# A change to a kernel

A Trainium2 kernel in raw Bass. Each change is traced through the code before it is run; then its result is given, and at the end why.

## The inputs

From the reference program:

~~~python
D_MODEL = 2048
BATCH = 1
SEQ = 512
DEPTH = 1
GRID_W = 64
CTX_LEN = 256
D_MIX = D_MODEL
D_FOURIER = D_MIX // 2
N_FOURIER_GROUPS = 4
FOURIER_GROUP = D_FOURIER // N_FOURIER_GROUPS
D_LRU = D_MIX - D_FOURIER
N_LRU_HEADS = 8
LRU_HEAD = D_LRU // N_LRU_HEADS
LRU_CONV = 4
LRU_C = 8.0
D_FF = 5632
FFN_CONV = 3
N_MOD = 6
EPS = 1e-6
POS_BASE = 10000.0
kernel_name = "hybrid_fourier_rglru_dit_block"
_drawn_inputs = setup_inputs
def setup_inputs(seed: int = 0) -> dict:
    key = jax.random.key(seed)
    ks = jax.random.split(key, 32)
    f32 = jnp.float32
    nrm = lambda k, shape, s: jax.random.normal(k, shape, f32) * s
    u = jax.random.uniform(ks[16], (DEPTH, 2, D_LRU), f32, 0.9, 0.999)
    a_base = u ** (1.0 / LRU_C)
    lam = jnp.log(a_base) - jnp.log1p(-a_base)
    return {
        "x": nrm(ks[0], (BATCH, SEQ, D_MODEL), 1.0),
        "c": nrm(ks[1], (BATCH, D_MODEL), 1.0),
        "ctx": nrm(ks[2], (BATCH, CTX_LEN, D_MODEL), 1.0),
        "c_ctx": nrm(ks[3], (D_MODEL,), 1.0),
        "w_ada": nrm(ks[4], (DEPTH, D_MODEL, N_MOD * D_MODEL), 0.5 * D_MODEL ** -0.5),
        "b_ada": nrm(ks[5], (DEPTH, N_MOD * D_MODEL), 0.01),
        "g_mix_pre": 1.0 + nrm(ks[6], (DEPTH, D_MODEL), 0.02),
        "g_mix_post": 1.0 + nrm(ks[7], (DEPTH, D_MODEL), 0.02),
        "g_ffn_pre": 1.0 + nrm(ks[8], (DEPTH, D_MODEL), 0.02),
        "g_ffn_post": 1.0 + nrm(ks[9], (DEPTH, D_MODEL), 0.02),
        "w_in": nrm(ks[10], (DEPTH, D_MODEL, D_FOURIER + 2 * D_LRU), D_MODEL ** -0.5),
        "conv_lru_w": nrm(ks[11], (DEPTH, LRU_CONV, D_LRU), LRU_CONV ** -0.5),
        "conv_lru_b": nrm(ks[12], (DEPTH, D_LRU), 0.01),
        "w_rec_gate": nrm(ks[13], (DEPTH, 2, N_LRU_HEADS, LRU_HEAD, LRU_HEAD), LRU_HEAD ** -0.5),
        "b_rec_gate": nrm(ks[14], (DEPTH, 2, D_LRU), 0.01),
        "w_in_gate": nrm(ks[15], (DEPTH, 2, N_LRU_HEADS, LRU_HEAD, LRU_HEAD), LRU_HEAD ** -0.5),
        "b_in_gate": nrm(ks[17], (DEPTH, 2, D_LRU), 0.01),
        "lru_lambda": lam,
        "w_fourier": nrm(ks[18], (DEPTH, N_FOURIER_GROUPS, FOURIER_GROUP, FOURIER_GROUP), FOURIER_GROUP ** -0.5),
        "b_fourier": nrm(ks[19], (DEPTH, D_FOURIER), 0.01),
        "w_out": nrm(ks[20], (DEPTH, D_MIX, D_MODEL), D_MIX ** -0.5),
        "w_up": nrm(ks[21], (DEPTH, D_MODEL, 2 * D_FF), D_MODEL ** -0.5),
        "conv_ffn_w": nrm(ks[22], (DEPTH, FFN_CONV, 2 * D_FF), FFN_CONV ** -0.5),
        "conv_ffn_b": nrm(ks[23], (DEPTH, 2 * D_FF), 0.01),
        "w_down": nrm(ks[24], (DEPTH, D_FF, D_MODEL), D_FF ** -0.5),
    }
def setup_inputs(seed=0):
    import zlib
    import numpy as np
    out = dict(_drawn_inputs(seed))
    spreads = {}
    factors = {'ctx': 5.817,
     'b_ada': 4.136,
     'g_mix_pre': 7.998,
     'g_mix_post': 8.0,
     'g_ffn_pre': 24.392,
     'g_ffn_post': 31.977,
     'conv_lru_b': 8.0,
     'b_rec_gate': 64.0,
     'b_in_gate': 64.0,
     'b_fourier': 64.0,
     'conv_ffn_b': 49.079}
    for name, (base, spread) in spreads.items():
        noise = np.random.default_rng([zlib.crc32(name.encode()), seed]).standard_normal(out[name].shape)
        drawn = base * np.exp(spread * noise) if base else spread * noise
        out[name] = __import__('jax').numpy.asarray(drawn.astype(out[name].dtype))
    for name, factor in factors.items():
        out[name] = (out[name] * factor).astype(out[name].dtype)
    return out
~~~

## The kernel

This version passes the check below. Parts that the changes do not touch are left out, as marked.

~~~python
from contextlib import ExitStack
import numpy as np
import concourse.bass as bass
from concourse import mybir
F32 = mybir.dt.float32
F32R = mybir.dt.float32r
ALU = mybir.AluOpType
ACT = mybir.ActivationFunctionType
ds = bass.ds
P = 128
D = 2048
KT = D // P
L = 512
# ... lines 14 to 31 left out
OUT_H = {}
for _m in range(4):
    OUT_H[_m] = (UF[-1] + 2 + _m, UF[-1] + 6 + _m)
for _m in range(4, KT):
    OUT_H[_m] = (UF[-1] + 10 + 2 * (_m - 4), UF[-1] + 11 + 2 * (_m - 4))
FIRST = 3
UP, DOWN = {}, {}
_n = OUT_H[KT - 1][1] + 1
FFN0 = _n
# ... lines 41 to 53 left out
H = L // 2
# ... lines 55 to 66 left out
LAST = [(_m, 0, L) for _m in range(4)] + [(_m, 0, H) for _m in range(4, KT)] + [(_m, H, L) for _m in range(4, KT)]
SPLIT = KT
DOWN_TILE = {DOWN[_c] + _u: KT * _c + 2 * _u + 2 for _c in range(NCH) for _u in range(KT // 2)}
COUNT = {}
for _n in range(UNITS):
    COUNT[_n] = _n + 1 - sum(_d <= _n for _d in DOWN_TILE)
AFTER_OUT = {0: (), 1: (), 2: (OUT_H[4][1],), 3: OUT_H[5]}
# ... lines 74 to 80 stand in the diff
ASLOTS = 3
ACOL = 1024
COLS = (0, 1, 2, 4, 3, 6, 7)
STRIPS = 5
EARLY = 8
STRIPS_AT = {OUT_H[4][1]: (0, 1)}
for _i in range(2, EARLY):
    STRIPS_AT[OUT_H[_i + 5][0]] = (_i,)
FFN_ADA = 5
ADA_RING = []
for _q in range(len(COLS) * KT):
# ... lines 92 to 98 stand in the diff
ADA_FREE = (0, 1, 2, 0, 3, 5, 6)
SUM_AFTER = {7: 2, 11: 3}
TAKE_AT = {8: 2, 12: 3}
ADA_OUT = (0, 0, 1, 2, 3, 3, 3, 4, 4, 4, 4, 3, 3, 3, 2, 0)
# ... lines 103 to 107 left out
for _name, _n in (("ones", P), ("ident", P), ("pick", 4), ("quarters", 4), ("cond", 2 * KT), ("b_ada", 6 * KT), ("g_mix_pre", KT), ("g_mix_post", KT),
# ... lines 109 to 120 left out
class Chain:
    def __init__(self, eng, sem):
        self.eng, self.sem, self.k = eng, sem, 0
    def step(self, ins):
        ins.then_inc(self.sem, 1)
# ... lines 126 to 128 left out
def build(nc, x1_d, x_t, ctx_t, par_d, late_d, stream, ada0, adabg, gates_d, tabs_d, wf_d, out_t):
    ctx = ExitStack()
    with ctx:
        def sem(name):
            return ctx.enter_context(nc.semaphore(name))
# ... lines 134 to 141 left out
        mod_x = sbuf(ctx, "mod_x", [P, 6 * KT])
# ... lines 143 to 148 left out
        late_raw, h_hi = twice(ctx, "late_raw", "h_hi", [P, KT, L])
        x0, h_lo = twice(ctx, "x0", "h_lo", [P, KT, L])
# ... lines 151 to 158 left out
        def tile(t, k, a=0, b=L):
            return t[:, ds(k * L + a, b - a)]
        ones, ident, pick, quarters = pcol("ones"), pcol("ident"), pcol("pick"), pcol("quarters")
        gain_x, gain_c, gain_y, gain_f, gain_d = (gain[:, KT * i:KT * i + KT] for i in range(5))
# ... lines 163 to 209 left out
        with ExitStack() as s:
            x1 = sbuf(s, "x1", [P, KT, L])
        t_raw, t_lo = twice(fin, "t_raw", "t_lo", [P, 4, 3 * H])
        t_hi = sbuf(fin, "t_hi", [P, 4, 3 * H], F32R)
# ... lines 214 to 216 left out
        acc = sbuf(fin, "acc", [P, KT * L])
        with ExitStack() as s:
            late_par = sbuf(s, "late_par", [P, NLATE])
            sq1 = sbuf(s, "sq1", [P, 2, L])
            ss1 = sbuf(s, "ss1", [P, L])
            ss_z = sbuf(s, "ss_z", [P, L])
# ... lines 223 to 240 left out
        def hi_unit(n):
# ... lines 242 to 244 left out
            return h_hi[:, 2 * i:2 * i + 2, :].rearrange("p k l -> p (k l)")
        def lo_unit(n):
# ... lines 247 to 249 left out
            return h_lo[:, 2 * i:2 * i + 2, :].rearrange("p k l -> p (k l)")
        def sums_of(n):
            if WSUM[n]:
                return sums1_raw[:, :], sums1_hi[:, :], sums1_lo[:, :]
# ... lines 254 to 259 stand in the diff
            return ada_raw0[:, :] if s == 0 else ada_raw12[:, s - 1, :]
        def sq_home(k):
            if k % 6 < 2:
                return sq0[:, k % 6, :]
            home = ada_raw0 if k % 6 < 4 else ada_acc0
# ... lines 265 to 267 left out
        def strip_raw(i):
            if i < EARLY:
                return acc[:, ds((12 + 2 * (i % 2)) * L, 2 * L)]
# ... lines 271 to 275 left out
        bank = [ctx.enter_context(nc.psum_tensor(f"bank{i}", [P, 512], F32)) for i in range(8)]
# ... lines 277 to 292 left out
        x_posed, sq_done, sq_added = sem("x_posed"), sem("sq_done"), sem("sq_added")
# ... lines 294 to 298 left out
        xz_added, diag_made, spread = sem("xz_added"), sem("diag_made"), sem("spread")
# ... lines 300 to 318 left out
        yc_rounded, yc_ready, y_copied = sem("yc_rounded"), sem("yc_ready"), sem("y_copied")
        h2_pre, h2_rounded, h2_ready = (sem(n) for n in ("h2_pre", "h2_rounded", "h2_ready"))
# ... lines 321 to 345 left out
        OUT_BANK = (0, 1, 3, 4)
# ... lines 347 to 349 left out
        def _(sp):
            def load_unit(n):
                if n >= UNITS - KEPT:
                    sp.wait_ge(*used(DOWN[NCH - 1] - 1))
                elif BEFORE[n] >= 0:
                    sp.wait_ge(*used(BEFORE[n]))
                sp.dma_start(raw_unit(n), stream[n]).then_inc(raw_sem(n)[0], 16)
            def load_a0(u):
                if u >= A0SLOTS:
                    sp.wait_ge(a0_used, u - A0SLOTS + 1)
                sp.dma_start(ada0_raw[:, u % A0SLOTS, :], ada0[u]).then_inc(a0_in[u % A0SLOTS], 16)
            sp.dma_start(x0[:, 0:4, :], x_t[:, 0:4, :]).then_inc(x_in[0], 16)
            sp.dma_start(pos0[:, :], late_d[:, NCONV:NLATE]).then_inc(pos_in, 16)
            sp.dma_start(par[:, :], par_d).then_inc(par_in, 16)
            for i in range(1, 4):
                sp.dma_start(x0[:, 4 * i:4 * i + 4, :], x_t[:, 4 * i:4 * i + 4, :]).then_inc(x_in[i], 16)
            for i in range(2):
                sp.dma_start(c0[:, 8 * i:8 * i + 8, :], ctx_t[:, 8 * i:8 * i + 8, :]).then_inc(c_in[i], 16)
# ... lines 368 to 373 left out
            for h in range(HEADS):
                if h > 0:
                    sp.wait_ge(gates_done, 2 * h)
                sp.dma_start(g_raw[:, :], gates_d[h]).then_inc(gate_in, 16)
                for n in range(SLOT0 + 4 * h + 4, SLOT0 + 4 * h + 8):
                    load_unit(n)
            def load_strip(i):
                if i > 1:
                    sp.wait_ge(strip_used, i - 1)
                sp.dma_start(strip_raw(i), adabg[STRIPS * KT + i]).then_inc(strip_in[i % 2], 16)
            def load_late_strips():
                sp.wait_ge(*used(OUT_H[KT - 1][1]))
                for i, half_of in enumerate((x0, late_raw)):
                    at = STRIPS * KT + EARLY + 4 * i
                    sp.dma_start(half_of[:, KT // 2:KT, :].rearrange("p (i k) l -> p i (k l)", k=2),
                                 adabg[at:at + 4].rearrange("i p c -> p i c")).then_inc(strip_late[i], 16)
            for n in range(SLOT0 + 4 * HEADS + 4, UNITS):
                load_unit(n)
                if n in STRIPS_AT:
                    if n == OUT_H[4][1]:
                        sp.wait_ge(yc_ready, KT)
                    for i in STRIPS_AT[n]:
                        load_strip(i)
                if n == FFN0 + 3:
# ... lines 398 to 404 stand in the diff
                sp.dma_start(half_of[:, KT // 2:KT, :], x1_d[:, 8 * i:8 * i + 8, :]).then_inc(x1_in_again, 16)
            for i in range(2 * KT):
                k, at = i % KT, i // KT * H
                if i < KT:
                    sp.wait_ge(out_pool, i + 1)
                else:
                    sp.wait_ge(out_ready, i - KT + 1)
                sp.dma_start(out_t[:, k, at:at + H], x1_back(k)[:, at:at + H]).then_inc(stored, 16)
            sp.wait_ge(stored, 16 * 2 * KT)
        @block.gpsimd
        def _(pool):
# ... lines 416 to 445 left out
            for i in range(4):
                pool.dma_start(x1[:, 4 * i:4 * i + 4, :], x_t[:, 4 * i:4 * i + 4, :]).then_inc(x1_in[i], 16)
# ... lines 448 to 450 left out
            for k in range(KT):
                pool.wait_ge(tail_scaled, k + 1)
                x = x1_back(k)[:, 0:H]
                nc.gpsimd.tensor_tensor(x, x, tile(acc, k, 0, H), ALU.add).then_inc(out_pool, 1)
        @block.scalar
        def _(act):
# ... lines 457 to 468 left out
            def square(dst, src, n, fewer=0):
                if n > 1:
                    act.wait_ge(sq_added, n - 1 + fewer)
                a.activation(dst, src, ACT.Square).then_inc(sq_done, 1)
            def std(b, rms):
                a.activation(rms, b[:, 0:rms.shape[-1]], ACT.Sqrt, bias=eps[:, :], scale=1.0 / D).then_inc(std_done, 1)
# ... lines 475 to 481 left out
            for k in range(KT):
                act.wait_ge(x_posed, k // 4 + 1)
                if k >= 12:
                    act.wait_ge(sq_added, 8 + 2 * ((k - 12) // 2))
                elif k >= 6:
                    act.wait_ge(sq_added, k - 5)
                a.activation(sq_home(k), x0[:, k, :], ACT.Square).then_inc(sq_done, 1)
            def square_c(k):
# ... lines 490 to 493 left out
                elif k > 1:
                    act.wait_ge(sq_added, KT - 2)
# ... lines 496 to 498 left out
            act.wait_ge(sq_added, KT)
# ... lines 500 to 510 left out
            def round_h(c):
                for k in range(2 * c, 2 * c + 2):
                    act.wait_ge(h_pre, 2 * k + 1)
                    a.activation(h_hi[:, k, :], x0[:, k, :], ACT.Identity, bias=mod_x[:, k:k + 1]).then_inc(h_rounded, 1)
                    act.wait_ge(h_pre, 2 * k + 2)
                    a.activation(hc_hi[:, k, :], c0[:, k, :], ACT.Identity, bias=mod_c[:, k:k + 1]).then_inc(h_rounded, 1)
# ... lines 517 to 527 left out
            def seeds(h):
                taps, bias = pcol("lru_conv_w", h * 4 + 2, 1), pcol("lru_conv_b", h, 1)
# ... lines 530 to 533 left out
                a.activation(xc[:, h % 2, C:C + L], bx[:, :], ACT.Identity, bias=bias, scale=taps).then_inc(xc_seed, 1)
                a.activation(xc[:, h % 2, 0:C], bc[:, 0:C], ACT.Identity, bias=bias, scale=taps).then_inc(xc_seed, 1)
            def sigmoids(h, d):
# ... lines 537 to 543 left out
                a.activation(lru_i[:, d, 0:C], bank[7][:, C:2 * C], ACT.Sigmoid, bias=bi).then_inc(gates_read, 1)
# ... lines 545 to 620 left out
            def round_yc(n):
# ... lines 622 to 624 left out
                a.activation(h_hi[:, n, :], src, ACT.Copy).then_inc(yc_rounded, 1)
# ... lines 626 to 678 left out
            def out_tile(m):
                act.wait_ge(*used(OUT_H[m][1]))
                b = bank[OUT_BANK[m % 4]]
                if m == KT - 1:
                    a.activation(tile(acc, m), b[:, :], ACT.Copy).then_inc(y_copied, 1)
                square(sq1[:, 0, :], b[:, :], KT + 2 * m)
                if m > 0:
                    act.wait_ge(sq_added, KT + 2 * m)
                a.activation(sq1[:, 1, :], b[:, :], ACT.Square, scale=gain_y[:, m:m + 1]).then_inc(sq_done, 1)
                if m < KT - 1:
                    a.activation(tile(acc, m), b[:, :], ACT.Copy).then_inc(y_copied, 1)
            act.wait_ge(yc_ready, KT)
            act.wait_ge(z_scale, 1)
            for m in range(KT):
                out_tile(m)
                hi(*AFTER_OUT[m])
            act.wait_ge(sums_y, 1)
            a.activation(tot[:, 4:8], bank[7][:, 0:4], ACT.Sqrt, bias=eps[:, :], scale=1.0 / D).then_inc(std_done, 1)
            act.wait_ge(x1_total, 1)
            a.activation(tot[:, 12:16], tot[:, 8:12], ACT.Sqrt, bias=eps[:, :], scale=1.0 / D).then_inc(std_done, 1)
# ... lines 699 to 706 stand in the diff
                    a.activation(ada_acc1[:, 0:2 * P], bank[2][:, 0:2 * P], ACT.Copy).then_inc(strip_copied, 1)
            def seed(src, dst, at, done):
                a.activation(dst, src, ACT.Identity, bias=lcol(late_par, "ffn_conv_b", at, 1),
                             scale=lcol(late_par, "ffn_conv_w", at * 3 + 1, 1)).then_inc(done, 1)
# ... lines 711 to 720 left out
            def seeds_of(n):
                if n > 1:
                    act.wait_ge(ffn_split, n - 1)
                if n < CH:
                    b = UP_BANK(n)
                    gate, value = bank[b[0]][:, :], bank[b[1]][:, :]
                    act.wait_ge(*used(FFN0 + 3 * FIRST + n if n < FIRST else UP[0, n] + 3))
# ... lines 728 to 739 left out
            for n in range(FIRST):
                u = FFN0 + 3 * FIRST + n
# ... lines 742 to 750 left out
            a.activation(first_of_two(h_hi[:, KT // 2:KT, :]), first_of_two(acc[:, KT // 2 * L:KT * L].rearrange("p (k l) -> p k l", l=L)),
# ... lines 752 to 755 left out
            def copy_first(n):
                act.wait_ge(*used(UP[n // CH, n % CH] + 2))
                act.wait_ge(conv_v, n)
                a.activation(up_sum[:, 0:H], bank[UP_BANK(n)[2]][:, 0:H], ACT.Copy).then_inc(first_copied, 1)
# ... lines 760 to 776 left out
            def tail_root(half):
                act.wait_ge(totals, half + 1)
                a.activation(tot[:, 2 * half:2 * half + 2], bank[4 + half][:, 0:2], ACT.Sqrt, bias=eps[:, :], scale=1.0 / D).then_inc(std_done, 1)
# ... lines 780 to 794 left out
        def _(pe):
# ... lines 796 to 803 left out
            for k in range(6):
                pe.wait_ge(sq_done, k + 1)
                t.matmul(bank[0][:, :], ones, sq_home(k), start=k == 0, stop=False).then_inc(sq_added, 1)
            for i in range(5):
                pe.wait_ge(sq_paired, i + 1)
                t.matmul(bank[0][:, :], ones, sq_home(7 + 2 * i), start=False, stop=i == 4).then_inc(sq_added, 2)
# ... lines 810 to 826 left out
            def add_c(k):
                pe.wait_ge(csq_done, k + 1)
                t.matmul(bank[1][:, 0:C], ones, csq_home(k), start=k == 0, stop=k == KT - 1).then_inc(csq_added, 1)
# ... lines 830 to 882 left out
            def half(out, n, which):
                pe.wait_ge(lo_done, n + 1)
                for j in range(8):
                    k = 8 * which + j
                    mm = three(out, *block_of(n, j), h_hi[:, k, :], h_lo[:, k, :], k == 0, k == KT - 1)
                mm.then_inc(unit_used, 1)
# ... lines 889 to 1013 left out
            def out_rest(*ks):
                for k in ks:
                    pe.wait_ge(yc_ready, k + 1)
                for m in range(4):
                    n = OUT_H[m][1]
                    pe.wait_ge(lo_done, n + 1)
                    for k in ks:
                        mm = three(bank[OUT_BANK[m]][:, :], *block_of(n, k - 8), h_hi[:, k, :], h_lo[:, k, :], False, k == KT - 1)
# ... lines 1022 to 1061 left out
                    mm = t.matmul(bank[2][32 * q:32 * q + 1, 0:256], csil[:, 2 * i:2 * i + 1], strip_raw(i)[:, 256 * q:256 * q + 256],
                                  start=i == 0, stop=i == KT - 1, tile_position=(0, 32 * q))
                mm.then_inc(strip_used, 1)
            def turn_strips():
                pe.wait_ge(strip_copied, 1)
# ... lines 1067 to 1092 stand in the diff
            token_sums(sq1[:, 1, :], bank[1], False, True).then_inc(sums_z, 1)
            pe.wait_ge(xz_added, KT)
            token_sums(ss_xz, bank[6], True, True).then_inc(sums_xz, 1)
# ... lines 1096 to 1103 stand in the diff
                    k = 4 * kg + j
                    pe.wait_ge(h2_ready, k + 1)
                    for pair in pairs:
                        b = UP_BANK(pair)
                        for i in range(2):
                            mm = three(bank[b[i]][:, :], *block_of(FFN0 + FIRST * kg + pair, 4 * i + j), h_hi[:, k, :], h_lo[:, k, :],
# ... lines 1110 to 1125 left out
            def four_tiles(n, kg, b, first, last):
                pe.wait_ge(lo_done, n + 1)
                for j in range(4):
                    k = 4 * kg + j
                    for i in range(2):
                        mm = three(bank[b[i]][:, :], *block_of(n, 4 * i + j), h_hi[:, k, :], h_lo[:, k, :], k == first, k == last)
                mm.then_inc(unit_used, 1)
            def seven_products(n, w, b):
# ... lines 1134 to 1141 left out
                for ab in range(2):
                    q = 2 * w + ab
                    k = KT // 2 + 2 * q
                    b11, b21 = ((h_hi[:, i, 0:H], h_lo[:, i, 0:H]) for i in (k, k + 1))
                    b22 = h_hi[:, k + 1, H:L], h_lo[:, k + 1, H:L]
                    t4 = t_hi[:, q, 2 * H:3 * H], t_lo[:, q, 2 * H:3 * H]
                    product(common[:, 0:H], block_of(n, ab), b11, q == 0, False)
# ... lines 1149 to 1191 left out
            for i, kg in enumerate((2, 3, 0, 1)):
# ... lines 1193 to 1199 left out
            def last_down(i, ks):
                m, a0, a1 = LAST[i]
                for k in ks:
                    mm = three(bank[m % 4][:, 0:a1 - a0], *block_of(DOWN[c] + m // 2, CH * (m % 2) + k), act_hi[:, k, a0:a1],
                               act_lo[:, k, a0:a1], k == 0, k == CH - 1)
                if k == CH - 1:
                    mm.then_inc(down_done, 1)
            def tail_totals(half):
                pe.wait_ge(sq_added, 3 * KT - 2 + (len(LAST) if half else SPLIT))
                for j in range(2):
                    at = half * H + P * j
# ... lines 1211 to 1217 stand in the diff
            for i in range(4):
                pe.wait_ge(lo_done, DOWN[c] + i // 2 + 1)
                last_down(i, range(CH - 1))
            pe.wait_ge(ffn_split, FT)
# ... lines 1222 to 1235 left out
        def _(dve):
            chain = Chain(dve, dve_chain)
            v = nc.vector
            def lo(*units):
                for n in units:
                    dve.wait_ge(hi_done, n + 1)
                    if n in WSUM:
                        v.tensor_tensor(lo_unit(n), raw_unit(n), hi_unit(n).bitcast(F32), ALU.subtract)
                        raw, high, low = sums_of(n)
                        v.tensor_tensor(low, raw, high.bitcast(F32), ALU.subtract).then_inc(lo_done, 1)
                    else:
                        v.tensor_tensor(lo_unit(n), raw_unit(n), hi_unit(n).bitcast(F32), ALU.subtract).then_inc(lo_done, 1)
            def add_square(ss, sq, n, first=False, fewer=0):
                dve.wait_ge(sq_done, n + 1)
                if first:
                    v.tensor_copy(ss, sq).then_inc(sq_added, 1)
                else:
                    dve.wait_ge(sq_added, n + fewer)
                    v.tensor_tensor(ss, ss, sq, ALU.add).then_inc(sq_added, 1)
# ... lines 1255 to 1259 left out
            def eat_ada(blocks):
                nonlocal eaten
                for _i in range(blocks):
# ... lines 1263 to 1266 left out
                    dst, scale = ada_acc(n), csil[:, 2 * k:2 * k + 1]
                    if k == 0:
                        if ADA_FREE[n]:
                            dve.wait_ge(ada_summed, ADA_FREE[n])
                        v.tensor_scalar(dst, ada_raw(s), scale, None, ALU.mult).then_inc(ada_eaten, 1)
                    else:
                        dve.wait_ge(ada_eaten, q)
                        v.scalar_tensor_tensor(dst, ada_raw(s), scale, dst, ALU.mult, ALU.add).then_inc(ada_eaten, 1)
                    eaten += 1
            def take_ada(n, b, col=0):
                dve.wait_ge(ada_summed, n + 1)
                at = 2 * KT + 8 * COLS[n]
                v.tensor_tensor(mod_x[:, at:at + 8], b[:, col:col + 8], pcol("b_ada", at, 8), ALU.add).then_inc(ada_read, 1)
# ... lines 1280 to 1298 left out
            def modulate(c):
# ... lines 1300 to 1309 left out
                for k in range(2 * c, 2 * c + 3):
# ... lines 1311 to 1315 left out
                    if k > 2 * c:
# ... lines 1317 to 1320 left out
                        v.scalar_tensor_tensor(hc_lo[:, j, :], c0[:, j, :], mod_c[:, j:j + 1], hc_hi[:, j, :].bitcast(F32),
                                               ALU.add, ALU.subtract).then_inc(h_ready, 1)
# ... lines 1323 to 1346 left out
            def convolve(h):
                bx, bc = ux_bank(h)
                dve.wait_ge(xc_seed, 2 * h + 2)
                for tap, off in ((0, -2), (1, -1), (3, 1)):
                    w = pcol("lru_conv_w", h * 4 + tap, 1)
                    for b, at, n in ((bx, C, L), (bc, 0, C)):
                        first, last = max(0, -off), min(n, n - off)
                        dst = xc[:, h % 2, at + first:at + last]
                        if tap:
                            chain.wait()
                        ins = v.scalar_tensor_tensor(dst, b[:, first + off:last + off], w, dst, ALU.mult, ALU.add)
                        if tap == 3 and at == 0:
                            ins.then_inc(xc_done, 1)
# ... lines 1360 to 1373 left out
            def finish_head(h):
                for d in range(2):
# ... lines 1376 to 1379 left out
                    if d == 0:
                        ins = v.tensor_tensor_scan(lru_u[:, d, :], lru_r[:, d, :], lru_i[:, d, :], 0.0, ALU.mult, ALU.add)
                    else:
# ... lines 1383 to 1386 left out
                        ins = v.tensor_tensor_scan(o, a, b, lru_u[:, d, 0:1], ALU.mult, ALU.add)
                    ins.then_inc(scan_done, 1)
# ... lines 1389 to 1393 left out
            def split_chan():
                dve.wait_ge(chan_hi_done, 1)
                v.tensor_tensor(chan_lo[:, :, :], chan_raw[:, :, :], chan_hi[:, :, :].bitcast(F32), ALU.subtract).then_inc(chan_lo_done, 1)
            def split_tok():
                dve.wait_ge(tok_hi_done, 1)
                v.tensor_tensor(tok_lo[:, :, :], tok_raw[:, :, :], tok_hi[:, :, :].bitcast(F32), ALU.subtract).then_inc(tok_lo_done, 1)
            def split_wf(g):
                dve.wait_ge(wf_hi_done, g + 1)
                v.tensor_tensor(wf_lo[:, :, :], wf_raw[:, :, :], wf_hi[:, :, :].bitcast(F32), ALU.subtract).then_inc(wf_lo_done, 1)
# ... lines 1403 to 1405 left out
            def fourier_input(n):
# ... lines 1407 to 1418 left out
                v.tensor_tensor(eo_lo[:, t, :, :], eo[:, :, :], eo_hi[:, t, :, :].bitcast(F32), ALU.subtract).then_inc(eo_split, 1)
            def split_m(g):
                for t in range(2):
                    dve.wait_ge(m_rounded, g * 2 + t + 1)
                    v.tensor_tensor(m_lo[:, t, :], bank[M_BANK[t]][:, :], m_hi[:, t, :].bitcast(F32), ALU.subtract).then_inc(m_split, 1)
            def split_p(g):
                for t in range(2):
                    dve.wait_ge(p_rounded, g * 2 + t + 1)
                    v.tensor_tensor(p_lo[:, t, :], bank[P_BANK[t]][:, :], p_hi[:, t, :].bitcast(F32), ALU.subtract).then_inc(p_split, 1)
            def read_nyq(g):
# ... lines 1429 to 1436 left out
                bias = pcol("b_fourier", g * 2, 2)
# ... lines 1438 to 1458 left out
            def split_yc(*tiles):
                for n in tiles:
                    src = tile(y_lru, n) if n < HEADS else tile(y_four, n - HEADS)
                    dve.wait_ge(yc_rounded, n + 1)
                    v.tensor_tensor(h_lo[:, n, :], src, h_hi[:, n, :].bitcast(F32), ALU.subtract).then_inc(yc_ready, 1)
# ... lines 1464 to 1466 left out
            for h in range(HEADS):
                n0 = SLOT0 + 4 * h
                dve.wait_ge(xc_round, h + 1)
                v.tensor_tensor(xc_lo[:, :], xc[:, h % 2, :], xc_hi[:, :].bitcast(F32), ALU.subtract).then_inc(xc_split, 1)
# ... lines 1471 to 1474 left out
                v.tensor_tensor(g_lo[:, :], g_raw[:, :], g_hi[:, :].bitcast(F32), ALU.subtract).then_inc(gate_lo, 1)
# ... lines 1476 to 1532 left out
            v.tensor_tensor(gain_y, mod_x[:, 2 * KT:3 * KT], pcol("g_mix_post"), ALU.mult).then_inc(z_scale, 1)
# ... lines 1534 to 1550 left out
            def place(i):
                dve.wait_ge(x1_in[i // 2], 16)
                v.tensor_tensor(*positions(x1, late_par, 2 * i, 2), ALU.add).then_inc(x_posed, 1)
            def cross(k):
                dve.wait_ge(y_copied, k + 1)
                dve.wait_ge(x_posed, 4 + k // 2 + 1)
                if k == 0:
                    v.scalar_tensor_tensor(ss_xz[:, :], tile(acc, k), gain_y[:, k:k + 1], x1[:, k, :],
                                           ALU.mult, ALU.mult).then_inc(xz_added, 1)
                else:
                    dve.wait_ge(xz_added, k)
                    chain.step(v.scalar_tensor_tensor(prod[:, :], tile(acc, k), gain_y[:, k:k + 1], x1[:, k, :], ALU.mult, ALU.mult))
# ... lines 1563 to 1566 left out
            for m in range(KT - 1):
                n = KT + 2 * m
                add_square(ss1[:, :], sq1[:, 0, :], n, first=m == 0)
                add_square(ss_z[:, :], sq1[:, 1, :], n + 1, first=m == 0)
                lo(*AFTER_OUT[m][:2])
# ... lines 1572 to 1578 left out
                lo(*AFTER_OUT[m][2:])
                if m in TAKE_AT:
                    take_ada(TAKE_AT[m], bank[5])
            dve.wait_ge(y_copied, KT)
            dve.wait_ge(x_posed, 12)
            dve.wait_ge(xz_added, KT - 1)
            chain.step(v.scalar_tensor_tensor(prod[:, :], tile(acc, KT - 1), gain_y[:, KT - 1:KT], x1[:, KT - 1, :], ALU.mult, ALU.mult))
            chain.wait()
            v.tensor_tensor(ss_xz[:, :], ss_xz[:, :], prod[:, :], ALU.add).then_inc(xz_added, 1)
            dve.wait_ge(ada_read, FFN_ADA - 1)
# ... lines 1589 to 1599 stand in the diff
            dve.wait_ge(sums_xz, 1)
            dve.wait_ge(sums_z, 1)
            chain.step(v.tensor_tensor(q, r1, bank[1][:, 0:4], ALU.mult))
            chain.wait()
# ... lines 1604 to 1606 left out
            chain.wait()
            v.tensor_tensor(q, q, tot[:, 0:4], ALU.add).then_inc(x1_total, 1)
            def residual(k):
                chain.step(v.scalar_tensor_tensor(tile(acc, k), tile(acc, k), gain_y[:, k:k + 1], bank[5][:, :], ALU.mult, ALU.mult))
# ... lines 1611 to 1620 stand in the diff
                turned_cols = bank[7][:, 8:16].rearrange("p (j q) -> p q j", j=2)
                new = mod_x[:, at:at + 8].rearrange("p (q j) -> p q j", j=2)
                bias = pcol("b_ada", at, 8).rearrange("p (q j) -> p q j", j=2)
                v.tensor_tensor(new, turned_cols, bias, ALU.add).then_inc(strip_read, 1)
                dve.wait_ge(strip_read, 1)
                chain.step(v.scalar_tensor_tensor(gain_f[:, half_k:KT], mod_x[:, at:at + 8], 1.0, pcol("g_ffn_pre", half_k, half_k),
                                                  ALU.add, ALU.mult))
            for k in range(KT):
                if k == 5:
# ... lines 1630 to 1642 stand in the diff
                                                  ALU.mult, ALU.add))
                chain.wait()
                v.scalar_tensor_tensor(dst[:, 0:L - 1], b[:, 1:L], lcol(late_par, "ffn_conv_w", at * 3 + 2, 1), dst[:, 0:L - 1],
                                       ALU.mult, ALU.add).then_inc(done, 1)
            def split_act(n, q):
                dve.wait_ge(ffn_round, n + 1)
                v.tensor_tensor(act_lo[:, q, :], cg[:, q % 2, :], act_hi[:, q, :].bitcast(F32), ALU.subtract).then_inc(ffn_split, 1)
            shifts = mod_x[:, 3 * KT + KT // 2:4 * KT]
            apart = small[:, 0:4]
            by_two = shifts.rearrange("p (q two) -> p q two", two=2)
            chain.step(v.tensor_tensor(apart, by_two[:, :, 1], by_two[:, :, 0], ALU.subtract))
            chain.wait()
            dve.wait_ge(x1_kept, 16 * 4)
            for q in range(4):
                k = KT // 2 + 2 * q
                a1, a2, b1, b2 = tile(acc, k, 0, H), tile(acc, k, H, L), tile(acc, k + 1, 0, H), tile(acc, k + 1, H, L)
                shift = shifts[:, 2 * q + 1:2 * q + 2]
                t2, t3, t4 = (t_raw[:, q, i * H:i * H + H] for i in range(3))
                chain.step(v.scalar_tensor_tensor(t3, b2, apart[:, q:q + 1], a2, ALU.add, ALU.subtract))
                chain.wait()
                chain.step(v.tensor_tensor(a2, a2, a1, ALU.subtract))
                chain.wait()
                chain.step(v.scalar_tensor_tensor(t2, b2, shift, a2, ALU.add, ALU.subtract))
                chain.wait()
                v.scalar_tensor_tensor(t4, b1, shift, t2, ALU.add, ALU.subtract).then_inc(t_made, 1)
            for q in range(4):
                dve.wait_ge(t_rounded, q + 1)
                v.tensor_tensor(t_lo[:, q, :], t_raw[:, q, :], t_hi[:, q, :].bitcast(F32), ALU.subtract).then_inc(t_ready, 1)
# ... lines 1671 to 1683 left out
            def sum_blocks(n):
# ... lines 1685 to 1700 left out
                v.tensor_tensor(r3, r2, s2, ALU.subtract).then_inc(blocks_summed, 1)
# ... lines 1702 to 1718 left out
            def add_down(c, m):
                dve.wait_ge(down_done, c * KT + m + 1)
                if c == 0:
                    v.tensor_copy(tile(acc, m), bank[4 + m % 4][:, :]).then_inc(down_added, 1)
                else:
                    v.tensor_tensor(tile(acc, m), tile(acc, m), bank[4 + m % 4][:, :], ALU.add).then_inc(down_added, 1)
# ... lines 1725 to 1734 left out
            v.tensor_tensor(first_of_two(h_lo[:, KT // 2:KT, :]), first_of_two(acc[:, KT // 2 * L:KT * L].rearrange("p (k l) -> p k l", l=L)),
                            first_of_two(h_hi[:, KT // 2:KT, :]).bitcast(F32), ALU.subtract).then_inc(t_ready, 1)
# ... lines 1737 to 1741 left out
            for c in range(1, NCH):
                for p in range(CH):
# ... lines 1744 to 1755 left out
                    if u + 5 in WSUM:
# ... lines 1757 to 1759 left out
                        lo(u + 5)
                    else:
                        lo(u + 5)
                        common_sums(n)
                        lo(u + 6)
                    if p == 0:
# ... lines 1766 to 1768 left out
                        lo(d + 3)
# ... lines 1770 to 1772 left out
                        for m in range(KT):
                            add_down(c - 1, m)
                            if m in (3, 5, 7, 9, 11):
                                lo(d + 4 + (m - 3) // 2)
# ... lines 1777 to 1780 left out
                        lo(d + 9)
            assert eaten == len(COLS) * KT
            chain.step(v.tensor_tensor(gain_d, mod_x[:, 5 * KT:6 * KT], pcol("g_ffn_post"), ALU.mult))
# ... lines 1784 to 1786 left out
            lo(DOWN[c] + 3)
            multiply(FT - 1)
            split_act(FT - 1, CH - 1)
            def add_last(i):
                m, a0, a1 = LAST[i]
                dve.wait_ge(down_done, c * KT + i + 1)
                v.tensor_tensor(tile(acc, m, a0, a1), tile(acc, m, a0, a1), bank[m % 4][:, 0:a1 - a0], ALU.add).then_inc(down_added, 1)
            def last_square(i):
                _, a0, a1 = LAST[i]
                add_square(ss2[:, a0:a1], cg[:, i % 2, 0:a1 - a0], i + 3 * KT, first=(i == 0), fewer=-2)
            def tail_factor(half):
                rms = tot[:, 2 * half:2 * half + 2]
                inverse_rms(4 + half, rms)
                for j in range(2):
                    at = half * H + P * j
                    ins = v.tensor_scalar(cv[:, at:at + P], ident, tot[:, 2 * half + j:2 * half + j + 1], None, ALU.mult)
# ... lines 1803 to 1809 stand in the diff
            for i in range(len(LAST)):
                add_last(i)
                if i > 0:
                    last_square(i - 1)
                if i < KEPT:
                    lo(DOWN[c] + 4 + i)
# ... lines 1816 to 1826 left out
            for k in range(KT):
                scale(1, (k,))
                dve.wait_ge(tail_scaled, KT + k + 1)
                x = x1_back(k)[:, H:L]
                v.tensor_tensor(x, x, tile(acc, k, H, L), ALU.add).then_inc(out_ready, 1)
def dft_tables():
# ... lines 1833 to 1840 left out
    for t, table in enumerate((np.cos(turn) * scale, np.sin(turn) * scale, np.cos(turn_tok), sines)):
# ... lines 1842 to 1880 left out
    both = np.stack([w_up[:FIRST], w_up[FT:FT + FIRST]]).reshape(2, FIRST, 2, P, 2, 4 * P)
# ... lines 1882 to 1931 left out
~~~

## The check

Each version is built for the chip and then run in the instruction-level simulator with its race detector on. The run must end, and the outputs must be finite and agree with the reference within bounds. A version can fail by a data race, a semaphore race, a deadlock, NaN or inf, wrong values, a read of memory that it has not written, or a refusal by the build. The simulator fills memory that was never written with NaN and refuses most reads of bytes that still belong to an earlier tile.

## Change 1, to the kernel above

~~~diff
--- before.py
+++ after.py
@@ -74,7 +74,7 @@
 for _m in range(4, KT):
     AFTER_OUT[_m] = (OUT_H[_m][0] + 4, OUT_H[_m][0] + 5)
 AFTER_OUT[KT - 2] = (FFN0, FFN0 + 1)
-AFTER_OUT[KT - 1] = (FFN0 + 2,)
+AFTER_OUT[KT - 1] = ()
 NADA = 8
 A0UNITS = KT // 2
 A0SLOTS = 12
@@ -92,7 +92,7 @@
     _s = _q % ASLOTS if _q < FFN_ADA * KT else 0
     _before = [_j for _j in range(_q) if ADA_RING[_j][0] == _s]
     ADA_RING.append((_s, len(_before) + 1, _before[-1] if _before else -1))
-AFTER_H2 = {1: (FFN0 + 3,), 3: (FFN0 + 4,), 5: (FFN0 + 5,), 7: (FFN0 + 6,), 8: (FFN0 + 7,), 11: (FFN0 + 8,), 12: (FFN0 + 9,), 14: (FFN0 + 10,),
+AFTER_H2 = {1: (FFN0 + 2,), 2: (FFN0 + 3,), 3: (FFN0 + 4,), 5: (FFN0 + 5,), 7: (FFN0 + 6,), 8: (FFN0 + 7,), 11: (FFN0 + 8,), 12: (FFN0 + 9,), 14: (FFN0 + 10,),
             15: (FFN0 + 11,)}
 CROSS_AT = ((), (), (), (), (0, 1), (2, 3), (4, 5), (6, 7), (8,), (9,), (10,), (11,), (12,), (13,), (14,), ())
 ADA_SLOT = (4, 4, 4, 4, 0, 4, 4, 4)
@@ -254,6 +254,8 @@
             return w_raw[:, SUMS0, 0:NSUM], w_hi[:, SUMS0, 0:NSUM], w_lo[:, SUMS0, 0:NSUM]
         def x1_back(k):
             return (late_raw if k < KT // 2 else x0)[:, KT // 2 + k % 8, :]
+        def halves_of_first(k):
+            return ((0, H), (H, L)) if k == 0 else ((0, L),)
         def first_of_two(x):
             return x.rearrange("p (q two) l -> p q two l", two=2)[:, :, 0, H:L]
         def ada_raw(s):
@@ -398,7 +400,7 @@
                     load_late_strips()
                 if n - FFN0 in (6, 8, 9, 11):
                     i = (6, 8, 9, 11).index(n - FFN0)
-                    sp.wait_ge(h2_pre, 4 * i + 4)
+                    sp.wait_ge(h2_pre, 4 * i + 5)
                     sp.dma_start(x1_d[:, 4 * i:4 * i + 4, :], x1[:, 4 * i:4 * i + 4, :]).then_inc(x1_kept, 16)
             sp.wait_ge(x1_kept, 16 * 4)
             for i, half_of in enumerate((late_raw, x0)):
@@ -699,8 +701,9 @@
             act.wait_ge(late_in, 16)
             for k in range(KT):
                 shift = mod_x[:, 3 * KT + k:3 * KT + k + 1]
-                act.wait_ge(h2_pre, k + 1)
-                a.activation(h_hi[:, k, :], tile(acc, k), ACT.Identity, bias=shift).then_inc(h2_rounded, 1)
+                for i, (a0, a1) in enumerate(halves_of_first(k)):
+                    act.wait_ge(h2_pre, k + 2 if k else 1 + i)
+                    a.activation(h_hi[:, k, a0:a1], tile(acc, k, a0, a1), ACT.Identity, bias=shift).then_inc(h2_rounded, 1)
                 hi(*AFTER_H2.get(k, ()))
                 if k == 3:
                     act.wait_ge(strip_used, KT)
@@ -1067,26 +1070,27 @@
                 for j in range(2):
                     mm = t.matmul(bank[7][:, 8 + 4 * j:12 + 4 * j], ada_acc1[:, P * j:P * j + P], quarters, start=True, stop=True)
                 mm.then_inc(strip_turned, 1)
+            def token_sums(ss, b, start, stop):
+                for j in range(4):
+                    mm = t.matmul(b[:, j:j + 1], ss[:, P * j:P * j + P], ones[:, 0:1], start=start and j == 0, stop=stop and j == 3)
+                return mm
             for m in range(4, KT):
                 pe.wait_ge(sq_done, KT + 2 * (m - 4) + 2)
                 pe.wait_ge(y_copied, m - 3)
-                for which in range(2):
-                    half(bank[OUT_BANK[m % 4]][:, :], OUT_H[m][which], which)
+                half(bank[OUT_BANK[m % 4]][:, :], OUT_H[m][0], 0)
+                if m == KT - 1:
+                    pe.wait_ge(sq_added, KT + 2 * m)
+                    token_sums(ss1, bank[7], True, False)
+                    pe.wait_ge(y_copied, m - 1)
+                    token_sums(ss_z, bank[1], True, False)
+                half(bank[OUT_BANK[m % 4]][:, :], OUT_H[m][1], 1)
                 if m < 4 + EARLY:
                     strip(m - 4)
                 if m in SUM_AFTER:
                     sum_ada(SUM_AFTER[m], bank[5])
-            def token_sums(ss, b, start, stop):
-                for j in range(4):
-                    mm = t.matmul(b[:, j:j + 1], ss[:, P * j:P * j + P], ones[:, 0:1], start=start and j == 0, stop=stop and j == 3)
-                return mm
-            def spread_tokens(diag, b):
-                t.matmul(b[:, :], ones, diag, start=True, stop=True).then_inc(spread, 1)
+            def spread_tokens(diag, b, a0=0, a1=L):
+                t.matmul(b[:, a0:a1], ones, diag[:, a0:a1], start=True, stop=True).then_inc(spread, 1)
             last = KT + 2 * KT
-            pe.wait_ge(sq_added, last - 2)
-            token_sums(ss1, bank[7], True, False)
-            pe.wait_ge(y_copied, KT - 1)
-            token_sums(ss_z, bank[1], True, False)
             pe.wait_ge(sq_done, last - 1)
             token_sums(sq1[:, 0, :], bank[7], False, True).then_inc(sums_y, 1)
             pe.wait_ge(sq_done, last)
@@ -1096,8 +1100,9 @@
             pe.wait_ge(ada_read, FFN_ADA - 1)
             pe.wait_ge(diag_made, 1)
             spread_tokens(ss1[:, :], bank[5])
-            pe.wait_ge(diag_made, 2)
-            spread_tokens(ss_z[:, :], bank[6])
+            for i in range(2):
+                pe.wait_ge(diag_made, 2 + i)
+                spread_tokens(ss_z[:, :], bank[6], H * i, H * i + H)
             def first_pairs(kg, pairs, which=range(4)):
                 pe.wait_ge(lo_done, FFN0 + FIRST * kg + pairs[-1] + 1)
                 for j in which:
@@ -1211,7 +1216,7 @@
                     mm = t.matmul(bank[4 + half][:, j:j + 1], ss2[:, at:at + P], ones[:, 0:1], start=True, stop=True)
                 mm.then_inc(totals, 1)
             def tail_spread(half):
-                pe.wait_ge(diag_made, 3 + half)
+                pe.wait_ge(diag_made, 4 + half)
                 t.matmul(bank[6 + half][:, 0:H], ones, cv[:, half * H:half * H + H], start=True, stop=True).then_inc(spread, 1)
             pe.wait_ge(ffn_split, FT - 1)
             pe.wait_ge(sum_v, FT - 1 - CH)
@@ -1589,11 +1594,10 @@
             half_k = KT // 2
             chain.step(v.scalar_tensor_tensor(gain_f[:, 0:half_k], mod_x[:, 4 * KT:4 * KT + half_k], 1.0, pcol("g_ffn_pre", 0, half_k),
                                               ALU.add, ALU.mult))
-            def diagonal(dst, col):
-                for j in range(4):
+            def diagonal(dst, col, blocks=range(4)):
+                for j in blocks:
                     ins = v.tensor_scalar(dst[:, P * j:P * j + P], ident, tot[:, col + j:col + j + 1], None, ALU.mult)
                 ins.then_inc(diag_made, 1)
-            lo(FFN0 + 2)
             inverse_rms(2, tot[:, 4:8])
             q, r1 = tot[:, 8:12], tot[:, 4:8]
             diagonal(ss1, 4)
@@ -1611,10 +1615,10 @@
                 chain.wait()
                 chain.step(v.tensor_tensor(x1[:, k, :], x1[:, k, :], tile(acc, k), ALU.add))
             inverse_rms(3, tot[:, 12:16])
-            diagonal(ss_z, 12)
+            diagonal(ss_z, 12, range(2))
+            diagonal(ss_z, 12, range(2, 4))
             dve.wait_ge(spread, 1)
             residual(0)
-            dve.wait_ge(spread, 2)
             def take_strips():
                 at = 2 * KT + 8 * STRIPS
                 dve.wait_ge(strip_turned, 1)
@@ -1630,13 +1634,19 @@
                     take_strips()
                     take_ada(4, bank[7], 16)
                 chain.wait()
-                v.scalar_tensor_tensor(tile(acc, k), x1[:, k, :], gain_f[:, k:k + 1], bank[6][:, :],
-                                       ALU.mult, ALU.mult).then_inc(h2_pre, 1)
-                if k + 1 < KT:
+                for i, (a0, a1) in enumerate(halves_of_first(k)):
+                    dve.wait_ge(spread, 2 + i if k == 0 else 3)
+                    v.scalar_tensor_tensor(tile(acc, k, a0, a1), x1[:, k, a0:a1], gain_f[:, k:k + 1], bank[6][:, a0:a1],
+                                           ALU.mult, ALU.mult).then_inc(h2_pre, 1)
+                if 0 < k < KT - 1:
                     residual(k + 1)
-                dve.wait_ge(h2_rounded, k + 1)
-                v.scalar_tensor_tensor(h_lo[:, k, :], tile(acc, k), mod_x[:, 3 * KT + k:3 * KT + k + 1],
-                                       h_hi[:, k, :].bitcast(F32), ALU.add, ALU.subtract).then_inc(h2_ready, 1)
+                for i, (a0, a1) in enumerate(halves_of_first(k)):
+                    dve.wait_ge(h2_rounded, k + 2 if k else 1 + i)
+                    ins = v.scalar_tensor_tensor(h_lo[:, k, a0:a1], tile(acc, k, a0, a1), mod_x[:, 3 * KT + k:3 * KT + k + 1],
+                                                 h_hi[:, k, a0:a1].bitcast(F32), ALU.add, ALU.subtract)
+                ins.then_inc(h2_ready, 1)
+                if k == 0:
+                    residual(1)
                 lo(*AFTER_H2.get(k, ()))
             def convolve_ffn(b, dst, at, done):
                 chain.step(v.scalar_tensor_tensor(dst[:, 1:L], b[:, 0:L - 1], lcol(late_par, "ffn_conv_w", at * 3, 1), dst[:, 1:L],
@@ -1803,7 +1813,7 @@
                 ins.then_inc(diag_made, 1)
             def scale(half, ks):
                 at = half * H
-                dve.wait_ge(spread, 3 + half)
+                dve.wait_ge(spread, 4 + half)
                 for k in ks:
                     piece = tile(acc, k, at, at + H)
                     v.scalar_tensor_tensor(piece, piece, gain_d[:, k:k + 1], bank[6 + half][:, 0:H], ALU.mult, ALU.mult).then_inc(tail_scaled, 1)
~~~

### Trace

1. Hunks in order.
- `AFTER_OUT[KT - 1] = ()` and `AFTER_H2`: unit FFN0+2 is split at k=1, FFN0+3 at k=2; `hi_done`, `lo_done`.
- `halves_of_first`: tile 0 in columns 0:256 and 256:512.
- SP: `h2_pre` wait 4i+5 before the `x1` store.
- ACT: `h_hi` tile 0 in two pieces; `h2_pre`, `h2_rounded`.
- PE: opening `token_sums` into bank[7] and bank[1] moved between the two `half` calls of m=15; `sq_added`, `y_copied`.
- PE: `spread_tokens` of `ss_z` in two matmuls into bank[6]; `diag_made`, `spread`.
- `tail_spread` wait 4+half.
- DVE: `diagonal` takes blocks; `lo(FFN0 + 2)` removed; `diagonal(ss_z, 12)` in two; `dve.wait_ge(spread, 2)` removed.
- DVE k loop in halves; `residual(1)` moved later.
- `scale` wait 4+half.

2. Split order. `lo` waits `hi_done, n + 1`, so the units must stay in order. ACT: FFN0 and FFN0+1 after m=14, then +2 (k=1), +3 (k=2), +4 (k=3), +5 (k=5). DVE follows the same `AFTER_H2`. The order is monotone. Does PE need FFN0+2 before ACT reaches k=1? `first_pairs` waits `lo_done, FFN0 + 3*kg + pairs[-1] + 1`; ACT's k=1 needs only `h2_pre` 3, which needs `spread` 3, issued on PE ahead of `first_pairs`. The load of FFN0+2 comes before SP's `h2_pre` waits, the first being at n=FFN0+6. No cycle forms in the printed lines; the body of `hi` is left out.

3. Counts. `h2_pre`: k=0 gives 1 and 2, tile k gives k+2, ending at 17. ACT waits 1, 2, then 3 for k=1, 9 for k=7, 17 for k=15, which matches. `h2_rounded` counts the same way and DVE waits the same numbers. `h2_ready` stays at one per tile, on the last `ins`. SP: i=0 stores `x1` tiles 0..3 and waits 5, which is tile 3; i=3 waits 17, tile 15. `diag_made`: ss1 1, ss_z 2 and 3, tail 4 and 5, against waits 1, 2, 3, `4 + half`. `spread`: 1, 2, 3, tail 4 and 5, against `4 + half`. Every printed wait is reachable and names its own producer.

4. Moved `token_sums`. At m=15, `KT + 2 * m` = 46 = old `last - 2`, and `m - 1` = 14 against the old `KT - 1` = 15. `sq_added` 46 follows `add_square` n=45, the m=14 add into `ss_z`; `ss1` is finished at 45. Both operands are complete. It needs `out_tile(14)`, which needs only `used(OUT_H[14][1])`, earlier on PE, so the wait is met.

5. Why did `y_copied` drop from 15 to 14? `OUT_BANK[m % 4]` gives bank 1 for m=13, bank 3 for m=14, bank 4 for m=15. Bank 1's last ACT reader is the copy of m=13, which is increment 14 (m=0 gives 1). Its squares are covered by `sq_added` 46, since `add_square` n=43 waited on `sq_done` 44. So 14 closes the write into bank[1].

6. Written-bits. The groups in bank[7] and bank[1] stay open while `half(..., 1)` of m=15 writes bank 4. The Trainium skill page "PSUM — Partial Sum Buffer" states that a first matmul clears bits only in its own bank. `half` with which=1 has k=8..15, so no start at all. `strip` runs only for m<12 and `sum_ada` for m=7 and 11, so nothing starts in banks 1 or 7 before the closing `token_sums`. In each opening call j=0 clears, j=1..3 overwrite, and the closing call adds. Earlier readers of bank[7] are in lines left out.

7. Removed `dve.wait_ge(spread, 2)`. The first read of bank[6] is now behind `dve.wait_ge(spread, 2 + i if k == 0 else 3)`. `take_strips` is only defined at that place and runs at k=5. The data dependence is kept per half: columns 0:256 at 2, columns 256:512 at 3.

8. The two spreads into bank[6]. PE: i=0 waits `diag_made` 2, writes `bank[6][:, 0:256]`, `spread` becomes 2; i=1 waits `diag_made` 3, writes `bank[6][:, 256:512]`, `spread` becomes 3. The second `start=True` clears bits and not data, so columns 0:256 keep their values. DVE order: both `diagonal` calls, wait `spread` 1, `residual(0)`, `chain.wait()`, then i=0: wait `spread` 2, read `bank[6][:, 0:256]`.

Is this read ordered against the second matmul? The read waits for `spread` ≥ 2, which the first matmul alone supplies. The second matmul waits for `diag_made` 3, a DVE increment made before the read, so it does not wait for the read either. `chain.wait()` concerns `dve_chain` only. No semaphore path joins the two in either direction. bank[6] is `[P, 512]` fp32, 2 KiB a partition, one bank, and both accesses cover all 128 partitions. The same PSUM page states that two engines on one bank and quadrant at once collide even on disjoint columns, and that the guard must go by bank. In time, `residual(0)` (two 512-column operations) lies between the last diagonal and the read, so the matmul has probably finished by then; the order is still not established by any wait. Finding: a TensorE write and a VectorE read of bank[6] that nothing orders. The old code held the read behind the single whole-bank matmul.

9. DVE neighbours at k=0. `residual(0)`, `chain.wait()`, then the two writes of `tile(acc, 0, ...)`: the add that read `acc` is waited for. The `h_lo` pieces read `acc` and `h_hi` behind `h2_rounded` 1 and 2, which follow `h2_pre` 1 and 2. ACT reads `acc` 0:256 while DVE writes 256:512; these are disjoint SBUF bytes. `h2_ready` sits on the second piece only; the PSUM page calls the VectorE queue strict FIFO, which orders issue, and the first piece has no increment of its own, so PE's read of `h_lo[:, 0, 0:256]` leans on the second piece's completion. This is a lesser doubt. `residual(1)` now follows, then k=1's `chain.wait()` covers its `x1[:, 1, :]` write. For k=14 `residual(15)` runs, and for k=15 none, so all sixteen are done once.

10. `diagonal(ss_z, 12, ...)` overwrites `ss_z` after `dve.wait_ge(sums_z, 1)`, whose matmul comes after the moved read of `ss_z`, and matmuls complete in program order by the Trainium skill page "TensorE: Matmul & The Clock Gate". PE's first spread reads `ss_z` 0:256 while DVE writes 256:512, disjoint SBUF columns. The new operands are SBUF inputs and a PSUM output of 256 columns, and each DVE instruction has one PSUM input; no space is added.

11. Weighing. Counts agree, no cycle appears, and the values follow the old ones. The fault is step 8: the read of `bank[6][:, 0:H]` behind `spread` 2 and the matmul into `bank[6][:, H:L]` share a bank with no ordering wait on any schedule, though actual overlap in time is unlikely. If the detector judged by bytes or by time alone, the version would pass. The forecast is a PSUM bank conflict on bank[6].

Verdict before the run: it fails with a data race (chance of passing: 30 in 100).

### Result

The version failed with a data race.

~~~text
PsumBankConflict: PSUM bank conflict (core 0): DVE READ(bank6) and the earlier PE WRITE(bank6) both use PSUM bank 6, partitions 0-31, and nothing orders them: the earlier instruction is PE instruction #3206 and engine DVE is only synchronized with PE instructions through #3205.
Prior Instruction I-7047 :  PE Matmult wait:S[diag_made]>=3 out=[dt.float32@bank6_set+256:[[512, 128], [1, 256]]] in=[dt.float32@ss_z_set+256:[[512, 128], [1, 256]], dt.float32@par_set:[[552, 128], [1, 128]]] start_tensor_calc=True stop_tensor_calc=True tile_size=(128, 128) tile_position=(0, 0)  update:S[spread]++1
Current Instruction I-17072 : DVE TensorScalarPtr wait:S[spread]>=2 out=[dt.float32@acc_set:[[8192, 128], [1, 256]]] in=[dt.float32@x1_set:[[8192, 128], [1, 256]], dt.float32@gain_set+48:[[80, 128], [1, 1]], dt.float32@bank6_set:[[512, 128], [1, 256]]] op0=AluOpType.mult reverse0=False op1=AluOpType.mult reverse1=False apply_transpose=False is_tensor_scalar_addr=False is_scalar_tensor_tensor=True is_tensor_tensor_scan=False negate_second_output=False  update:S[h2_pre]++1
~~~

## Trying a fix

Step 8 found this fault: I-7047 is the second `spread_tokens` matmul, into `bank6+256` behind `diag_made` 3, and I-17072 is the k=0 read of `bank6` behind `spread` 2. PE #3206 supplies `spread` 3, so the read must wait for 3.

~~~diff
--- before.py
+++ after.py
@@ -1636,5 +1636,5 @@
                 chain.wait()
                 for i, (a0, a1) in enumerate(halves_of_first(k)):
-                    dve.wait_ge(spread, 2 + i if k == 0 else 3)
+                    dve.wait_ge(spread, 3)
                     v.scalar_tensor_tensor(tile(acc, k, a0, a1), x1[:, k, a0:a1], gain_f[:, k:k + 1], bank[6][:, a0:a1],
                                            ALU.mult, ALU.mult).then_inc(h2_pre, 1)
~~~

Every DVE read of `bank[6]` in the k loop now follows both matmuls into it. No cycle arises: both `diagonal` calls precede the wait, and PE needs only `diag_made` 2 and 3. No count or byte changes, and the halves of tile 0 still go separately to ACT. What remains is a second fault hidden by the first, such as one around the moved `token_sums` and left-out readers of `bank[7]`. Chance of passing: 88 in 100.

The patched version passed the check.

The run confirms that holding the first read for `spread` 3 removes the reported conflict and leaves no second fault that this check finds; the patched version was not run on a chip. The patch cures the fault. It gives up the early read of `bank[6][:, 0:H]`, so the split spread no longer lets DVE read the first half ahead of the second matmul; ACT still gets tile 0 in halves. "PE needs only `diag_made` 2 and 3" is too narrow: PE first waits `ada_read` and `diag_made` 1.

## Why change 1 failed

The rule comes from the Trainium skill page "PSUM — Partial Sum Buffer": two engines that access one bank and quadrant at the same time collide even on disjoint columns. On a chip an overlap in time raises `PSUM_COLLISION` and can give the reader wrong data; whether these two overlap there is not run. Before the change a single matmul wrote the whole bank, and `dve.wait_ge(spread, 2)` covered it.

The trace in hindsight. The forecast was right, and step 8 decided it. Two steps are worded too strongly, and neither touches the fault. Step 4 says `out_tile(14)` needs only `used(OUT_H[14][1])`, but the printed code also waits there on `sq_added` 43 and 44, DVE's two adds of m=13. Step 10 gives each DVE instruction one PSUM input, but the `h_lo` pieces have none. The message settles step 11's doubt: for two engines in one PSUM bank and quadrant the detector judges by bank and ordering, not by bytes or time. Step 8's "probably finished by then" is a guess, not run. Steps 2 and 6 rested on left-out lines (`hi`, earlier readers of bank[7]); step 4's starting count of `sq_added` is in the printed PE lines, six increments of 1 and five of 2, which make 16. Step 9's doubt, `h2_ready` on the second piece only, is outside the repair's line; the patched version passed the check, which settles nothing about the chip.

To carry over. When one matmul into a PSUM bank is split by columns so that a reader on another engine can start early, check that waits order this read against every TensorE write into the same bank and quadrant, or that the later piece goes to a different bank.
